# Start-up order, PE warm-up, norm statistics placement and PSUM bank assignment in a two-layer hybrid attention and conv-FFN kernel

A Trainium2 kernel in Tile, reviewed for correctness before it was run.

## The reference

~~~python
import math
import jax, jax.numpy as jnp
from jax import lax
import numpy as np
D_MODEL = 1024
BATCH = 1
SEQ = 512
DEPTH = 2
CHUNK = 64
Q_BLOCK = 128
EPS = 1e-6
NEG = -1e30
FOX_HEADS = 4
FOX_DIM = 64
DIFF_HEADS = 4
DIFF_QK = 64
DIFF_V = 2 * DIFF_QK
MLA_HEADS = 4
MLA_NOPE = 64
MLA_ROPE = 32
MLA_V = 64
MLA_Q_RANK = 256
MLA_KV_RANK = 128
ROPE_THETA = 10000.0
D_FF = 2816
CONV_W = 3
MIX_WIDTH = FOX_HEADS * FOX_DIM + DIFF_HEADS * DIFF_V + MLA_HEADS * MLA_V
IN_SIZES = (FOX_HEADS * FOX_DIM, FOX_HEADS * FOX_DIM, FOX_HEADS * FOX_DIM, FOX_HEADS,
            DIFF_HEADS * 2 * DIFF_QK, DIFF_HEADS * 2 * DIFF_QK, DIFF_HEADS * DIFF_V,
            MLA_Q_RANK, MLA_KV_RANK, MLA_ROPE)
IN_COLS = sum(IN_SIZES)
kernel_name = 'hybrid_fox_diff_mla_convffn'
def rmsnorm(x, g):
    xf = x.astype(jnp.float32)
    y = xf * lax.rsqrt(jnp.mean(xf * xf, axis=-1, keepdims=True) + EPS)
    return (y * g.astype(jnp.float32)).astype(x.dtype)
def to_heads(t, h):
    b, s, _ = t.shape
    return t.reshape(b, s, h, -1).transpose(0, 2, 1, 3)
def merge_heads(t):
    b, h, s, d = t.shape
    return t.transpose(0, 2, 1, 3).reshape(b, s, h * d)
def rope(x, pos):
    half = x.shape[-1] // 2
    inv = 1.0 / (ROPE_THETA ** (jnp.arange(half, dtype=jnp.float32) / half))
    ang = pos[:, None] * inv[None, :]
    cos, sin = jnp.cos(ang), jnp.sin(ang)
    xf = x.astype(jnp.float32)
    x1, x2 = xf[..., :half], xf[..., half:]
    return jnp.concatenate([x1 * cos - x2 * sin, x1 * sin + x2 * cos], axis=-1).astype(x.dtype)
def block_attention(q, k, v, bias_fn, scale):
    b, h, s, _ = q.shape
    dv = v.shape[-1]
    ki = jnp.arange(s)
    def one(blk):
        start = blk * Q_BLOCK
        qb = lax.dynamic_slice_in_dim(q, start, Q_BLOCK, axis=2)
        qi = start + jnp.arange(Q_BLOCK)
        sc = jnp.einsum('bhqd,bhkd->bhqk', qb, k).astype(jnp.float32) * scale
        p = jax.nn.softmax(sc + bias_fn(qi, ki), axis=-1).astype(v.dtype)
        return jnp.einsum('bhqk,bhkd->bhqd', p, v)
    out = lax.map(one, jnp.arange(s // Q_BLOCK))
    return out.transpose(1, 2, 0, 3, 4).reshape(b, h, s, dv)
def chunk_mask(qi, ki):
    return (ki[None, :] // CHUNK) <= (qi[:, None] // CHUNK)
def fox_group(q, k, v, f_logit, f_bias):
    q, k, v = to_heads(q, FOX_HEADS), to_heads(k, FOX_HEADS), to_heads(v, FOX_HEADS)
    logf = jax.nn.log_sigmoid((f_logit + f_bias).astype(jnp.float32))
    cum = jnp.cumsum(logf, axis=1).transpose(0, 2, 1)
    def bias(qi, ki):
        cq = jnp.take(cum, qi, axis=2)
        d = cq[..., :, None] - cum[..., None, :]
        return jnp.where((ki[None, :] <= qi[:, None])[None, None], d, NEG)
    return merge_heads(block_attention(q, k, v, bias, FOX_DIM ** -0.5))
def diff_group(q, k, v, lq1, lk1, lq2, lk2, norm_g, lam_init):
    q, k, v = to_heads(q, DIFF_HEADS), to_heads(k, DIFF_HEADS), to_heads(v, DIFF_HEADS)
    q1, q2 = q[..., :DIFF_QK], q[..., DIFF_QK:]
    k1, k2 = k[..., :DIFF_QK], k[..., DIFF_QK:]
    slopes = 2.0 ** (-8.0 * jnp.arange(1, DIFF_HEADS + 1, dtype=jnp.float32) / DIFF_HEADS)
    def bias(qi, ki):
        dist = jnp.abs(qi[:, None] - ki[None, :]).astype(jnp.float32)
        alibi = -slopes[:, None, None] * dist[None]
        return jnp.where(chunk_mask(qi, ki)[None], alibi, NEG)[None]
    scale = DIFF_QK ** -0.5
    o1 = block_attention(q1, k1, v, bias, scale)
    o2 = block_attention(q2, k2, v, bias, scale)
    lam = (jnp.exp(jnp.sum(lq1.astype(jnp.float32) * lk1.astype(jnp.float32)))
           - jnp.exp(jnp.sum(lq2.astype(jnp.float32) * lk2.astype(jnp.float32))) + lam_init)
    o = o1 - lam.astype(o1.dtype) * o2
    o = rmsnorm(o, norm_g) * (1.0 - lam_init)
    return merge_heads(o)
def mla_group(c_q, c_kv, k_rope_raw, q_norm_g, w_uq, kv_norm_g, w_ukv, pos):
    q = to_heads(rmsnorm(c_q, q_norm_g) @ w_uq, MLA_HEADS)
    q = jnp.concatenate([q[..., :MLA_NOPE], rope(q[..., MLA_NOPE:], pos)], axis=-1)
    kv = to_heads(rmsnorm(c_kv, kv_norm_g) @ w_ukv, MLA_HEADS)
    k_nope, v = kv[..., :MLA_NOPE], kv[..., MLA_NOPE:]
    k_r = rope(k_rope_raw[:, None], pos)
    k = jnp.concatenate([k_nope, jnp.broadcast_to(k_r, k_nope.shape[:3] + (MLA_ROPE,))], axis=-1)
    def bias(qi, ki):
        return jnp.where(chunk_mask(qi, ki), 0.0, NEG)[None, None]
    return merge_heads(block_attention(q, k, v, bias, (MLA_NOPE + MLA_ROPE) ** -0.5))
def causal_dwconv(u, w, b):
    s = u.shape[1]
    up = jnp.pad(u, ((0, 0), (CONV_W - 1, 0), (0, 0)))
    y = b
    for j in range(CONV_W):
        y = y + up[:, j:j + s, :] * w[j]
    return y
def setup_inputs(seed: int = 0) -> dict:
    key = jax.random.key(seed)
    ks = jax.random.split(key, 24)
    n = jax.random.normal
    f32 = jnp.float32
    return {
        'x': n(ks[0], (BATCH, SEQ, D_MODEL), f32),
        'ln1_g': 1.0 + 0.02 * n(ks[1], (DEPTH, D_MODEL), f32),
        'w_in': n(ks[2], (DEPTH, D_MODEL, IN_COLS), f32) * D_MODEL ** -0.5,
        'fgate_b': 2.0 + 0.5 * n(ks[3], (DEPTH, FOX_HEADS), f32),
        'lam_q1': 0.1 * n(ks[4], (DEPTH, DIFF_QK), f32),
        'lam_k1': 0.1 * n(ks[5], (DEPTH, DIFF_QK), f32),
        'lam_q2': 0.1 * n(ks[6], (DEPTH, DIFF_QK), f32),
        'lam_k2': 0.1 * n(ks[7], (DEPTH, DIFF_QK), f32),
        'diff_norm_g': 1.0 + 0.02 * n(ks[8], (DEPTH, DIFF_V), f32),
        'q_norm_g': 1.0 + 0.02 * n(ks[9], (DEPTH, MLA_Q_RANK), f32),
        'w_uq': n(ks[10], (DEPTH, MLA_Q_RANK, MLA_HEADS * (MLA_NOPE + MLA_ROPE)), f32) * MLA_Q_RANK ** -0.5,
        'kv_norm_g': 1.0 + 0.02 * n(ks[11], (DEPTH, MLA_KV_RANK), f32),
        'w_ukv': n(ks[12], (DEPTH, MLA_KV_RANK, MLA_HEADS * (MLA_NOPE + MLA_V)), f32) * MLA_KV_RANK ** -0.5,
        'w_o': n(ks[13], (DEPTH, MIX_WIDTH, D_MODEL), f32) * MIX_WIDTH ** -0.5,
        'ln2_g': 1.0 + 0.02 * n(ks[14], (DEPTH, D_MODEL), f32),
        'w_up': n(ks[15], (DEPTH, D_MODEL, 2 * D_FF), f32) * D_MODEL ** -0.5,
        'conv_w': n(ks[16], (DEPTH, CONV_W, 2 * D_FF), f32) * CONV_W ** -0.5,
        'conv_b': 0.02 * n(ks[17], (DEPTH, 2 * D_FF), f32),
        'w_down': n(ks[18], (DEPTH, D_FF, D_MODEL), f32) * D_FF ** -0.5,
        'final_g': 1.0 + 0.02 * n(ks[19], (D_MODEL,), f32),
    }
def reference(x, ln1_g, w_in, fgate_b, lam_q1, lam_k1, lam_q2, lam_k2, diff_norm_g,
              q_norm_g, w_uq, kv_norm_g, w_ukv, w_o, ln2_g, w_up, conv_w, conv_b,
              w_down, final_g):
    pos = jnp.arange(x.shape[1], dtype=jnp.float32)
    split_points = np.cumsum(IN_SIZES)[:-1].tolist()
    for i in range(DEPTH):
        lam_init = 0.8 - 0.6 * math.exp(-0.3 * i)
        h = rmsnorm(x, ln1_g[i]) @ w_in[i]
        (fq, fk, fv, ff, dq, dk, dv, c_q, c_kv, k_r) = jnp.split(h, split_points, axis=-1)
        o_fox = fox_group(fq, fk, fv, ff, fgate_b[i])
        o_diff = diff_group(dq, dk, dv, lam_q1[i], lam_k1[i], lam_q2[i], lam_k2[i],
                            diff_norm_g[i], lam_init)
        o_mla = mla_group(c_q, c_kv, k_r, q_norm_g[i], w_uq[i], kv_norm_g[i], w_ukv[i], pos)
        x = x + jnp.concatenate([o_fox, o_diff, o_mla], axis=-1) @ w_o[i]
        up = causal_dwconv(rmsnorm(x, ln2_g[i]) @ w_up[i], conv_w[i], conv_b[i])
        g, u = up[..., :D_FF], up[..., D_FF:]
        x = x + (jax.nn.silu(g) * u) @ w_down[i]
    return rmsnorm(x, final_g)
_drawn_inputs = setup_inputs
def setup_inputs(seed=0):
    import zlib
    import numpy as np
    out = dict(_drawn_inputs(seed))
    spreads = {}
    factors = {'diff_norm_g': 3.974,
     'q_norm_g': 8.0,
     'kv_norm_g': 8.0,
     'ln2_g': 2.961,
     'conv_b': 2.958,
     'final_g': 2.838}
    for name, (base, spread) in spreads.items():
        noise = np.random.default_rng([zlib.crc32(name.encode()), seed]).standard_normal(out[name].shape)
        drawn = base * np.exp(spread * noise) if base else spread * noise
        out[name] = __import__('jax').numpy.asarray(drawn.astype(out[name].dtype))
    for name, factor in factors.items():
        out[name] = (out[name] * factor).astype(out[name].dtype)
    return out
~~~

## The kernel before

This version passed the check below.

Parts that the change does not touch are left out, as marked.

~~~python
import math
import numpy as np
import concourse.bass as bass
import concourse.tile as tile
from concourse import mybir
F32 = mybir.dt.float32
F32R = mybir.dt.float32r
AF = mybir.ActivationFunctionType
ALU = mybir.AluOpType
PSUM = bass.MemoryType.PSUM
P = 128
D = 1024
S = 512
DEPTH = 2
NT = S // P
KD = D // P
EPS = 1e-6
NEG = -1e30
FOX_H, DIFF_H, MLA_H = 4, 4, 4
NOPE, ROPE = 64, 32
D_FF = 2816
NFT = D_FF // P
HALF = NFT // 2
TAIL = 3
TMX = 292
PL = 8 + 8 + 2 + 1 + 1 + 3 * 44 + 44 + 4
O_LN1, O_LN2, O_QN, O_KVN, O_DN, O_CW, O_CB, O_FB = 0, 8, 16, 18, 19, 20, 152, 196
NPAR = DEPTH * PL
C_ID, C_TRI, C_ONE, C_CAU, C_COS, C_SIN, C_MLA, C_ALI = 0, 128, 256, 384, 512, 576, 640, 1152
NCST = C_ALI + S
BIG = 3.0e38
HALVES = (slice(0, 64), slice(64, 128))
FM_ORDER = [0, 2, 1, 3, 4, 8, 5, 9, 6, 10, 12, 13, 14, 7, 11]
CUT_AHEAD, CUT_BUFS = 2, 4
WIDTH, SLACK = 2, -1.5
def lam_init_of(l):
    return 0.8 - 0.6 * math.exp(-0.3 * l)
class Plan:
    LAG = {"PE": 0.2, "ACT": 0.13, "DVE": 0.13, "POOL": 0.13}
    def __init__(self):
        self.busy = {e: [] for e in self.LAG}
        self.written, self.used, self.slots = {}, {}, {}
        self.pe = 0.0
    def cost(self, eng, op, out, n, kw):
        if eng == "PE":
            if op == "transpose":
                return 0.109
            if out.dtype == F32 and kw["rhs"].dtype == F32:
                return 0.214
            return max(0.108, n * 0.000418)
        if eng == "ACT":
            extra = sum(not isinstance(kw.get(k, 0.0), (int, float)) for k in ("scale", "bias", "accum_out"))
            return 0.08 + 0.00086 * n + 0.09 * extra
        if eng == "DVE":
            if op == "scalar_tensor_tensor":
                return 0.125 + 0.00105 * n if n > 64 else 0.08
            return 0.065 + (0.00066 if op in ("tensor_scalar", "tensor_copy") else 0.00105) * n
        if kw.get("op") == ALU.pow:
            return 0.15 + 0.2 * n
        return 0.245 + 0.00083 * n if op in ("tensor_scalar", "memset") else 0.1 + 0.0022 * n
    def place(self, eng, ready, cost):
        if eng == "PE":
            start = max(self.pe, ready)
            self.pe = start + cost
            return start + cost
        spans = self.busy[eng]
        spans[:] = [s for s in spans if s[1] > self.pe - 30.0]
        start = ready
# ... lines 69 to 75 left out
    def slot(self, tag):
        names, bufs = self.slots.get(tag, ([], 1))
        return self.used.get(names[-bufs], 0.0) if len(names) >= bufs else 0.0
    def tile(self, tag, bufs, t):
        names, _ = self.slots.setdefault(tag, ([], bufs))
        self.written[t.name] = self.slot(tag), "DVE"
        names.append(t.name)
        return t
    def when(self, tiles):
        return max([0.0] + [sum((e, self.LAG[by])) for e, by in (self.written.get(t.name, (0.0, "DVE")) for t in tiles)])
    def run(self, eng, op, real, args, kw):
        aps = [a for a in args if hasattr(a, "tensor")]
        out = kw.get("out", aps[0] if aps else None)
# ... lines 89 to 137 left out
def build(tc, xT, cst, par, lamv, w_fm, w_dv, w_fx, w_uq, w_ukv, w_o, w_o2, w_up, w_dn, w_dt, fin, out):
# ... lines 139 to 142 left out
    with ctx:
        cp = ctx.enter_context(tc.tile_pool(name="cp", bufs=1))
        ap_ = ctx.enter_context(tc.tile_pool(name="ap", bufs=45))
        vp = ctx.enter_context(tc.tile_pool(name="vp", bufs=4))
        pp = ctx.enter_context(tc.tile_pool(name="pp", bufs=1))
        wp = ctx.enter_context(tc.tile_pool(name="wp", bufs=9))
        up_ = ctx.enter_context(tc.tile_pool(name="up", bufs=2))
        rp = ctx.enter_context(tc.tile_pool(name="rp", bufs=5))
        lp = ctx.enter_context(tc.tile_pool(name="lp", bufs=3))
        sp = ctx.enter_context(tc.tile_pool(name="sp", bufs=6))
        mp = ctx.enter_context(tc.tile_pool(name="mp", bufs=3, space=PSUM))
        qp = ctx.enter_context(tc.tile_pool(name="qp", bufs=2, space=PSUM))
        tp = ctx.enter_context(tc.tile_pool(name="tp", bufs=2, space=PSUM))
        op_ = ctx.enter_context(tc.tile_pool(name="op", bufs=1, space=PSUM))
        def A(shape=(P, S), dt=F32R):
            return ap_.tile(list(shape), dt, name="a", tag="a")
        def V():
            return vp.tile([P, 4, P], F32R, name="v", tag="v")
        def W(shape=(P, S), dt=F32):
            return wp.tile(list(shape), dt, name="w", tag="w")
        def U():
            return plan.tile("u", 2, up_.tile([P, S], F32, name="u", tag="u"))
        def B(qt):
            return plan.tile(f"b{qt}", 1, pp.tile([P, (qt + 1) * P], F32, name=f"b{qt}", tag=f"b{qt}"))
        def R():
            return rp.tile([P, S], F32, name="r", tag="r")
        def small(n, name):
            return sp.tile([P, n], F32, name=name, tag=name, bufs=6 if n <= NT else 2 if n <= 16 else 1)
        def mm_ps():
            return plan.tile("mm", 3, mp.tile([P, S], F32, name="mm", tag="mm"))
        def sc_ps():
            return plan.tile("sc", 2, qp.tile([P, S], F32, name="sc", tag="sc"))
        def at_ps():
            return plan.tile("at", 2, tp.tile([P, S], F32, name="at", tag="at"))
        def o_ps():
            return plan.tile("o", 1, op_.tile([P, S], F32, name="o", tag="o"))
        x = [cp.tile([P, S], F32, name=f"x{j}") for j in range(KD)]
        c_sb = cp.tile([P, NCST], F32, name="c_sb")
        par_sb = cp.tile([P, NPAR], F32, name="par_sb")
        mhalf = cp.tile([P, NT], F32, name="mhalf")
        ones = cp.tile([P, 2], F32, name="ones")
        nc.gpsimd.memset(ones, 1.0)
        nc.gpsimd.memset(mhalf, -0.5)
        nc.scalar.dma_start(par_sb, par)
        warm = small(2, "warm")
        nc.scalar.activation(warm, ones, AF.Copy)
        ident = c_sb[:, C_ID:C_ID + P]
        def col(l, o, j=0):
            k = l * PL + o + j
            return par_sb[:, k:k + 1]
        chunks = []
        for l in range(DEPTH):
            fx = [(w_fx[l, c], (TMX, TMX)) for c in range(4)]
            fm = [(w_fm[l, i], (S, S)) for i in range(15)]
            chunks += fx + fm[0:1] + fm[2:3] + [(w_dv[l, c], (S, S)) for c in range(4)]
            chunks += [fm[i] for i in FM_ORDER[2:13]] + [(w_uq[l], (384, 384))]
            chunks += [fm[i] for i in FM_ORDER[13:]] + [(w_ukv[l], (S,))]
            chunks += [(w_o[l, j], (384, 384)) for j in range(KD)] + [(w_o2[l, c], (S, S)) for c in range(2)]
            for half in range(2):
                chunks += [(w_up[l, ft, gu], (S, S)) for ft in range(half * HALF, (half + 1) * HALF) for gu in range(2)]
                for j in range(KD):
                    if half and l == DEPTH - 1:
                        chunks.append((w_dn[l, j, :, HALF * P:(NFT - TAIL) * P], (S, (HALF - TAIL - 4) * P)))
                        if j % 2 and j // 2 < TAIL:
                            chunks.append((w_dt[j // 2], (S, S)))
                        continue
                    for c0, c1 in ((0, 6), (6, HALF)):
                        k0, n = half * HALF + c0, c1 - c0
                        chunks.append((w_dn[l, j, :, k0 * P:(k0 + n) * P], (384, n * P - 384)))
        raws, ready = {}, []
        pieces = [(i, sum(ws[:b]), w) for i, (_, ws) in enumerate(chunks) for b, w in enumerate(ws)]
        state = {"load": 0, "cut": 0, "use": 0}
        def load():
            src, ws = chunks[state["load"]]
            raw = plan.tile("raw", 3, lp.tile([P, 1024], F32, name="raw", tag="raw"))[:, :sum(ws)]
            plan.written[raw.tensor.name] = plan.written[raw.tensor.name][0] + 3.6, "DVE"
            nc.sync.dma_start(raw, src)
            raws[state["load"]] = raw
            state["load"] += 1
        for j in range(KD):
            nc.sync.dma_start(x[j], xT[j * P:(j + 1) * P, :])
            if j in (0, 2, 4):
                load()
        nc.sync.dma_start(c_sb, cst)
        def ahead():
            while state["cut"] < min(len(pieces), state["use"] + CUT_AHEAD):
                i, off, w = pieces[state["cut"]]
                while state["load"] < min(len(chunks), i + 3):
                    load()
                src = raws[i][:, off:off + w]
                if chunks[i][0].tensor.name == w_dt.tensor.name:
                    hi, lo = A(), A()
                else:
                    hi, lo = (plan.tile(v, CUT_BUFS, lp.tile([P, S], F32R, name=v, tag=v, bufs=CUT_BUFS))[:, :w] for v in ("whi", "wlo"))
                nc.scalar.activation(hi, src, AF.Copy)
                eng = nc.gpsimd if off and chunks[i][0].tensor.name == w_fm.tensor.name else nc.vector
                eng.tensor_tensor(out=lo, in0=src, in1=hi.bitcast(F32), op=ALU.subtract)
                ready.append((hi, lo))
                state["cut"] += 1
        def weights(w, src):
            i, off, n = pieces[state["use"]]
            assert n == w and chunks[i][0].tensor.name == src.tensor.name, (chunks[i], w)
            state["use"] += 1
            ahead()
            return ready[state["use"] - 1]
        def mm3(out, a, b, first, last):
            nc.tensor.matmul(out, lhsT=a[0], rhs=b[0], start=first, stop=False)
            nc.tensor.matmul(out, lhsT=a[0], rhs=b[1], start=False, stop=False)
            nc.tensor.matmul(out, lhsT=a[1], rhs=b[0], start=False, stop=last)
        def sl(pair, *idx):
            return pair[0][idx], pair[1][idx]
        def split(src, rows=P, cols=S, lo_eng=None, scale=None):
            hi = A((rows, cols))
            lo = A((rows, cols))
            if scale is None:
                nc.scalar.activation(hi, src, AF.Copy)
                (lo_eng or nc.vector).tensor_tensor(out=lo, in0=src, in1=hi.bitcast(F32), op=ALU.subtract)
            else:
                nc.scalar.activation(hi, src, AF.Copy, scale=scale)
                nc.vector.scalar_tensor_tensor(out=lo, in0=src, scalar=scale, in1=hi.bitcast(F32), op0=ALU.mult, op1=ALU.subtract)
            return hi, lo
        def inv_rms(sq_tiles, n, name):
            ps = at_ps()
            for t in range(NT):
                nc.tensor.matmul(ps[:, t:t + 1], lhsT=sq_tiles[:, t * P:(t + 1) * P], rhs=ones[:, 0:1], start=True, stop=True)
            return inv_root(ps[:, 0:NT], n, name)
        def inv_root(sums, n, name):
            m = sums.shape[1]
            v = small(NT, "v" + name)[:, :m]
            nc.vector.tensor_scalar(out=v, in0=sums, scalar1=1.0 / n, scalar2=EPS, op0=ALU.mult, op1=ALU.add)
            rs = small(NT, "rs" + name)[:, :m]
            nc.gpsimd.tensor_tensor(out=rs, in0=v, in1=mhalf[:, :m], op=ALU.pow)
            return rs
        def over_partitions(cols):
            ps = at_ps()
            for t in range(NT):
                nc.tensor.transpose(ps[:, t * P:(t + 1) * P], in_=cols[t].broadcast_to([P, P]), identity=ident)
            return ps
        class Norm:
            def __init__(self, g):
                self.g, self.acc, self.xs, self.squares, self.rb = g, None, [], 0, None
            def halves(self, j):
                self.xs.append(split(x[j], scale=self.g(j)))
            def square(self, eng=None):
                j = self.squares
                self.squares += 1
                sq = R() if j == 0 else W()
                nc.scalar.activation(sq, x[j], AF.Square)
                if j == 0:
                    self.acc = sq
                else:
                    (eng or nc.gpsimd).tensor_tensor(out=self.acc, in0=self.acc, in1=sq, op=ALU.add)
            def ready(self, k):
                while len(self.xs) <= min(k, KD - 1):
                    self.halves(len(self.xs))
                    if len(self.xs) > 2:
                        self.square()
            def sums(self):
                while self.squares < KD:
                    self.square()
                self.rs = inv_rms(self.acc, D, "n")
            def spread(self):
                ps = over_partitions([self.rs[:, t:t + 1] for t in range(NT)])
                self.rb = R()
                nc.scalar.activation(self.rb, ps, AF.Copy)
        def scores(q, k, qt):
            n = (qt + 1) * P
            ps = sc_ps()
            mm3(ps[:, :n], sl(q, slice(None), slice(qt * P, (qt + 1) * P)), sl(k, slice(None), slice(0, n)), True, True)
            return ps
        def soft(ps, qt, t, bias, scale):
            n = (qt + 1) * P
            nm = small(1, "nm")
            nc.vector.tensor_tensor_reduce(out=t[:, :n], in0=ps[:, :n], in1=bias, scale=-scale, scalar=BIG, op0=ALU.add, op1=ALU.min, accum_out=nm)
            s = small(1, "ssum")
            nc.scalar.activation(t[:, :n], t[:, :n], AF.Exp, scale=-1.0, bias=nm, accum_out=s)
# ... lines 319 to 321 left out
        def row_tile(qt):
            return plan.tile(f"row{qt}", 2, pp.tile([P, (qt + 1) * P], F32, name=f"row{qt}", tag=f"row{qt}", bufs=2))
        def transposed(rows, kt):
            ps = at_ps()
            n = S - kt * P
            for i in range(NT - kt):
                nc.tensor.transpose(ps[:, i * P:(i + 1) * P], in_=rows[kt + i][:, kt * P:(kt + 1) * P], identity=ident)
            bufs = 2 if kt == 3 else 1
            hi, lo = (plan.tile(f"{v}{kt}", bufs, pp.tile([P, n], F32R, name=f"{v}{kt}", tag=f"{v}{kt}", bufs=bufs)) for v in ("ph", "pl"))
            nc.scalar.activation(hi, ps[:, :n], AF.Copy)
            nc.vector.tensor_tensor(out=lo, in0=ps[:, :n], in1=hi.bitcast(F32), op=ALU.subtract)
            return hi, lo
        class Job:
            def __init__(self, name, gates):
                self.name, self.gates, self.stages, self.at = name, gates, [], 0
            def add(self, fn, needs=lambda: ([], None)):
                self.stages.append((fn, needs))
            def finished(self):
# ... lines 340 to 404 left out
        def lambdas():
            lam_sb = W()
            nc.scalar.dma_start(lam_sb, lamv)
            for l in range(DEPTH):
                e = cp.tile([P, 2], F32, name=f"lame{l}")
# ... lines 410 to 414 left out
                nl = cp.tile([P, 1], F32, name=f"nlam{l}")
                nc.vector.tensor_tensor(out=nl, in0=e[:, 0:1], in1=e[:, 1:2], op=ALU.subtract)
                nc.vector.tensor_scalar(out=nl, in0=nl, scalar1=lam_init_of(l), scalar2=-1.0, op0=ALU.add, op1=ALU.mult)
                gs = cp.tile([P, 1], F32, name=f"dng{l}")
                nc.vector.tensor_scalar(out=gs, in0=col(l, O_DN), scalar1=1.0 - lam_init_of(l), scalar2=None, op0=ALU.mult)
                lam_done.append((nl, gs))
        def attention(l, norm):
# ... lines 422 to 437 left out
            def stacked_queries(i, scale=1.0):
# ... lines 439 to 441 left out
                for m in range(2):
# ... lines 443 to 445 left out
                    if scale == 1.0:
                        nc.vector.tensor_tensor(out=q[other], in0=t[own], in1=q[own].bitcast(F32), op=ALU.subtract)
                    else:
                        nc.vector.scalar_tensor_tensor(out=q[other], in0=t[own], scalar=scale, in1=q[own].bitcast(F32), op0=ALU.mult, op1=ALU.subtract)
                    got[i].append(q)
                yield f"fm{i}"
            def stacked_keys(i):
# ... lines 453 to 455 left out
                for m in range(2):
                    k, lo = A(), A()
                    own, other = HALVES[m], HALVES[1 - m]
                    nc.gpsimd.memset(lo[other].bitcast(F32), 0.0)
                    nc.scalar.activation(k[own], t[own], AF.Copy)
                    nc.vector.tensor_tensor(out=lo[own], in0=t[own], in1=k[own].bitcast(F32), op=ALU.subtract)
                    nc.scalar.activation(k[other], t[own], AF.Copy)
                    got[i].append((k, lo))
                yield f"fm{i}"
            def stacked_tiles(iq, ik):
                return lambda: [*got[iq], *(t for pair in got[ik] for t in pair)]
            def stacked_scores(iq, ik, m):
                def f(qt):
                    n = (qt + 1) * P
                    q, (k, lo) = got[iq][m], got[ik][m]
                    c = slice(qt * P, n)
                    ps = sc_ps()
                    nc.tensor.matmul(ps[:, :n], lhsT=q[:, c], rhs=k[:, :n], start=True, stop=False)
                    nc.tensor.matmul(ps[:, :n], lhsT=q[:, c], rhs=lo[:, :n], start=False, stop=True)
                    return ps
                return f
            def tm(w, width, between=lambda k: None):
                acc = [mm_ps(), mm_ps(), sc_ps(), sc_ps()]
                for k in range(KD):
                    norm.ready(k + 1)
                    hi, lo = weights(width, w)
                    between(k)
                    for t in range(NT):
                        mm3(acc[t][:, :width], sl(xs[k], slice(None), slice(t * P, (t + 1) * P)), (hi, lo), k == 0, k == KD - 1)
                return acc
            def packed_values(s, rs):
                v = V()
                hi = v[:, :, 0:64]
                nc.scalar.activation(hi, s, AF.Copy, scale=rs)
                nc.vector.scalar_tensor_tensor(out=v[:, :, 64:P], in0=s, scalar=rs, in1=hi.bitcast(F32), op0=ALU.mult, op1=ALU.subtract)
                return v
            norm.ready(0)
            acc = tm(w_fx, TMX)
            first = stacked_queries(FM_ORDER[0])
            next(first)
            norm.sums()
            next(first), next(first)
            norm.spread()
            for _ in first:
                pass
            marks[f"fm{FM_ORDER[0]}"] = 0.0
            rs1 = norm.rs
            fv = [packed_values(acc[t][:, 0:256].rearrange("p (h d) -> p h d", h=4), rs1[:, t:t + 1]) for t in range(NT)]
            z = small(NT * 4, "z")
            kr = small(NT * ROPE, "kr")
            for t in range(NT):
                nc.vector.scalar_tensor_tensor(out=z[:, 4 * t:4 * t + 4], in0=acc[t][:, 256:260], scalar=rs1[:, t:t + 1], in1=par_sb[:, l * PL + O_FB:l * PL + O_FB + 4], op0=ALU.mult, op1=ALU.add)
                nc.vector.tensor_scalar(out=kr[:, ROPE * t:ROPE * (t + 1)], in0=acc[t][:, 260:292], scalar1=rs1[:, t:t + 1], scalar2=None, op0=ALU.mult)
            for _ in stacked_keys(FM_ORDER[1]):
                pass
            marks[f"fm{FM_ORDER[1]}"] = 0.0
            nz = NT * 4
            e = small(nz, "e")
            nc.vector.scalar_tensor_tensor(out=e, in0=z, scalar=-1.0, in1=z, op0=ALU.mult, op1=ALU.min)
            nc.scalar.activation(e, e, AF.Exp)
            u = small(nz, "u")
            nc.vector.tensor_scalar(out=u, in0=e, scalar1=1.0, scalar2=None, op0=ALU.add)
            ln = small(nz, "ln")
            nc.scalar.activation(ln, u, AF.Ln)
            d = small(nz, "d")
            nc.vector.scalar_tensor_tensor(out=d, in0=u, scalar=-1.0, in1=e, op0=ALU.add, op1=ALU.subtract)
            ru = small(nz, "ru")
            nc.vector.reciprocal(ru, u)
            nc.vector.tensor_tensor(out=d, in0=d, in1=ru, op=ALU.mult)
            nc.vector.tensor_tensor(out=ln, in0=ln, in1=d, op=ALU.subtract)
            lf = small(nz, "lf")
            nc.vector.scalar_tensor_tensor(out=lf, in0=z, scalar=0.0, in1=ln, op0=ALU.min, op1=ALU.subtract)
            cum = small(nz, "cum")
            cum_ps = at_ps()
            def cumulate(k):
                qt = k - 1
                if not 0 <= qt < NT:
                    return
                for t in range(qt + 1):
                    c = C_TRI if t == qt else C_ONE
                    nc.tensor.matmul(cum_ps[:, 4 * qt:4 * qt + 4], lhsT=c_sb[:, c:c + P], rhs=lf[:, 4 * t:4 * t + 4], start=t == 0, stop=t == qt)
                if qt == NT - 1:
                    nc.vector.tensor_copy(cum, cum_ps[:, 0:nz])
            def rotate(dst, src, cs, sn, shape, name):
                hf = ROPE // 2
                full = (slice(None),) * (len(shape) - 1)
                lo_, hi_ = full + (slice(0, hf),), full + (slice(hf, ROPE),)
                n = 1
                for m in shape[1:]:
                    n *= m
                pat = {4: "p (t h d) -> p t h d", 3: "p (h d) -> p h d"}[len(shape)]
                dims = dict(t=shape[1], h=shape[2]) if len(shape) == 4 else dict(h=shape[1])
                ts = [small(n, f"{name}{i}").rearrange(pat, **dims) for i in range(4)]
                for o, (v, w) in zip(ts, ((lo_, cs), (hi_, sn), (lo_, sn), (hi_, cs))):
                    nc.gpsimd.tensor_tensor(out=o, in0=src[v], in1=w, op=ALU.mult)
                nc.gpsimd.tensor_tensor(out=dst[lo_], in0=ts[0], in1=ts[1], op=ALU.subtract)
                nc.gpsimd.tensor_tensor(out=dst[hi_], in0=ts[2], in1=ts[3], op=ALU.add)
            hf = ROPE // 2
            krr = small(NT * ROPE, "krr")
            cs4, sn4 = (c_sb[:, o:o + NT * hf].rearrange("p (t o d) -> p t o d", t=NT, o=1) for o in (C_COS, C_SIN))
            rotate(krr.rearrange("p (t o d) -> p t o d", t=NT, o=1), kr.rearrange("p (t o d) -> p t o d", t=NT, o=1), cs4, sn4, [P, NT, 1, hf], "ro")
            acc = tm(w_dv, S, cumulate)
            dv = []
            for t in range(NT):
                dv.append(split(acc[t], scale=rs1[:, t:t + 1]))
            if not lam_done:
                lambdas()
            nlam, dng = lam_done[l]
            def latent(i0, n, gcol, name):
                sq_sum, out = None, []
                for j in range(n):
                    yield from fm(i0 + j)
                    t = got[i0 + j]
                    sq = W()
                    nc.scalar.activation(sq, t, AF.Square)
                    if sq_sum is None:
                        sq_sum = sq
                    else:
                        nc.gpsimd.tensor_tensor(out=sq_sum, in0=sq_sum, in1=sq, op=ALU.add)
                    out.append(split(t, scale=col(l, gcol, j)))
                got[name] = out, sq_sum
            def latent_root(name, n):
                out, sq = got[name]
                got[name] = out, inv_rms(sq, n, name)
                yield
            QW = MLA_H * (NOPE + ROPE)
            MD = NOPE + ROPE
            def turned(src, h):
                ps = at_ps()
                for t in range(NT):
                    nc.tensor.transpose(ps[:MD, t * P:(t + 1) * P], in_=src[t][:, h, :], identity=ident)
                return split(ps[:MD, :], rows=MD)
            def cs_of(t):
# ... lines 589 to 620 left out
            def out_first():
                for j in range(KD):
# ... lines 623 to 630 left out
                    nc.vector.tensor_tensor(out=x[j], in0=ps, in1=x[j], op=ALU.add)
            def projections(tiles):
                for i in tiles:
                    if i < 2 or 4 <= i < 8:
# ... lines 635 to 639 left out
            fillers = [(None, f) for f in fillers] + [("fox3", mla_keys()), ("diff3", out_first())]
            def turn_job(src, name):
                job = Job(name, [src, "fm11"])
                got[name] = []
# ... lines 644 to 653 left out
            def halves_mul(vs, h):
# ... lines 655 to 663 left out
                return mul
            def pair_put(key, par, j):
                def put(o):
                    low = U()
# ... lines 668 to 703 left out
            def diff(h):
# ... lines 705 to 720 left out
                def rms():
# ... lines 722 to 724 left out
                    for t in range(NT):
                        c = slice(t * P, (t + 1) * P)
                        nc.tensor.transpose(ps[:, c], in_=of[:, c], identity=ident)
                    for t in range(NT):
                        junk = U()
                        nc.scalar.activation(junk[:, :P], ps[:, t * P:(t + 1) * P], AF.Square, accum_out=v[:, t:t + 1])
                    box[f"drs{h}"] = inv_root(v, P, "d")
                def scale():
# ... lines 733 to 736 left out
                    oT[2 + h] = split(of, scale=dng)
                job.add(rms, lambda: ([box[f"df{h}"]], "at"))
                job.add(scale, lambda: ([box[f"drs{h}"]], "at"))
                return job
            def mla(h):
                pair, par = divmod(h, 2)
                return head_job(f"mla{h}", ["qT", "kT"], [lambda qt: scores(got["qT"][h], got["kT"][h], qt)],
                                lambda: [*got["qT"][h], *got["kT"][h]],
                                lambda qt: c_sb[:, C_MLA + S - (qt + 1) * P:C_MLA + S], MD ** -0.5,
                                halves_mul(lambda: got["mv"], h), pair_put(f"m{pair}", par, 6 + pair), plain)
            jobs = [fox(h) for h in range(FOX_H)] + [diff(h) for h in range(DIFF_H)] + [mla(h) for h in range(MLA_H)]
            weave(jobs, side, fillers, marks)
            for j in range(KD):
                ps = mm_ps()
                if j % 2 == 0:
                    hi, lo = weights(S, w_o2)
                for k in range(2):
                    c = slice((j % 2 * 2 + k) * P, (j % 2 * 2 + k + 1) * P)
                    mm3(ps, (hi[:, c], lo[:, c]), oT[6 + k], k == 0, k == 1)
                nc.vector.tensor_tensor(out=x[j], in0=ps, in1=x[j], op=ALU.add)
                nxt.halves(j)
                nxt.square()
            return nxt
        def ffn(l, norm):
            last = l == DEPTH - 1
            nxt = None if last else Norm(lambda j: col(l + 1, O_LN1, j))
            for half in range(2):
                hT = []
                for ft in range(half * HALF, (half + 1) * HALF):
                    y2, tiles = [], []
                    def raw(ps):
                        for k in range(KD):
                            if k % 4 == 0:
                                hi, lo = weights(S, w_up)
                            c = slice(k % 4 * P, (k % 4 + 1) * P)
                            mm3(ps, (hi[:, c], lo[:, c]), norm.xs[k], k == 0, k == KD - 1)
                            if ft == 0 and k == 3 and len(tiles) == 2:
                                norm.spread()
                    for gu in range(2):
                        if len(tiles) == gu:
                            tiles.append(mm_ps())
                            raw(tiles[-1])
                        if norm.rb is None:
                            norm.sums()
                            tiles.append(mm_ps())
                            raw(tiles[-1])
                        ps = tiles[gu]
                        a = U()
                        nc.vector.tensor_tensor(out=a, in0=ps, in1=norm.rb, op=ALU.mult)
                        y = W()
                        ch = gu * NFT + ft
                        nc.scalar.activation(y, a, AF.Identity, scale=col(l, O_CW, 88 + ch), bias=col(l, O_CB, ch))
                        for s_, o in ((1, 44), (2, 0)):
                            nc.vector.scalar_tensor_tensor(out=y[:, s_:], in0=a[:, :S - s_], scalar=col(l, O_CW, o + ch), in1=y[:, s_:], op0=ALU.mult, op1=ALU.add)
                        y2.append(y)
                    g, u = y2
                    nc.scalar.activation(g, g, AF.Silu)
                    nc.vector.tensor_tensor(out=u, in0=u, in1=g, op=ALU.mult)
                    hT.append(split(u, lo_eng=nc.gpsimd))
                turned_down = last and half == 1
                n, per = (HALF - TAIL, 4) if turned_down else (HALF, 3)
                kept = []
                for j in range(KD):
                    ps = mm_ps()
                    for i in range(n):
                        if i % per == 0:
                            hi, lo = weights(min(per, n - i) * P, w_dn)
                        c = slice(i % per * P, (i % per + 1) * P)
                        mm3(ps, (hi[:, c], lo[:, c]), hT[i], i == 0, i == n - 1)
                    nc.vector.tensor_tensor(out=x[j], in0=ps, in1=x[j], op=ALU.add)
                    if turned_down and j % 2 and j // 2 < TAIL:
                        kept.append([weights(S, w_dt) for _ in range(2)])
                    if half == 1 and not last:
                        nxt.halves(j)
                        nxt.square()
            if last:
                finish(kept, hT[n:])
            return nxt
        def finish(wts, hT):
            g = [A((P, S), F32) for _ in range(2)]
            for c in range(2):
                nc.sync.dma_start(g[c], fin[:, c * S:(c + 1) * S])
            xt = {}
            for c in range(2):
                for t in range(NT):
                    ps = (sc_ps, at_ps)[t % 2]()
                    for j in range(4):
                        nc.tensor.transpose(ps[:, j * P:(j + 1) * P], in_=x[4 * c + j][:, t * P:(t + 1) * P], identity=ident)
                    xt[t, c] = W()
                    nc.scalar.activation(xt[t, c], ps, AF.Copy)
            for t in range(NT):
                ss = small(2, "ss")
                for c in range(2):
                    ps = mm_ps()
                    for i, h in enumerate(hT):
                        mm3(ps, sl(h, slice(None), slice(t * P, (t + 1) * P)), wts[i][c], i == 0, i == TAIL - 1)
                    nc.vector.tensor_tensor(out=xt[t, c], in0=ps, in1=xt[t, c], op=ALU.add)
                    junk = U()
                    nc.scalar.activation(junk, xt[t, c], AF.Square, accum_out=ss[:, c:c + 1])
                    (nc.vector if c else nc.gpsimd).tensor_tensor(out=xt[t, c], in0=xt[t, c], in1=g[c], op=ALU.mult)
                s1 = small(1, "s1")
                nc.vector.tensor_tensor(out=s1, in0=ss[:, 0:1], in1=ss[:, 1:2], op=ALU.add)
                rs = inv_root(s1, D, "f")
                nc.scalar.activation(xt[t, 0], xt[t, 0], AF.Copy, scale=rs)
                nc.sync.dma_start(out[t * P:(t + 1) * P, 0:S], xt[t, 0])
                nc.vector.tensor_scalar(out=xt[t, 1], in0=xt[t, 1], scalar1=rs, scalar2=None, op0=ALU.mult)
                nc.sync.dma_start(out[t * P:(t + 1) * P, S:D], xt[t, 1])
        norm = Norm(lambda j: col(0, O_LN1, j))
        for l in range(DEPTH):
            norm = attention(l, norm)
            norm = ffn(l, norm)
def columns(v):
    v = np.asarray(v)
    return v.reshape(-1, P).T
def kernel(x, ln1_g, w_in, fgate_b, lam_q1, lam_k1, lam_q2, lam_k2, diff_norm_g,
           q_norm_g, w_uq, kv_norm_g, w_ukv, w_o, ln2_g, w_up, conv_w, conv_b,
           w_down, final_g):
    import concourse.bacc as bacc
    from concourse.bass_utils import run_bass_kernel_spmd
    n = np.asarray
    w_in, w_uq, w_ukv, w_o, w_up, w_down = map(n, (w_in, w_uq, w_ukv, w_o, w_up, w_down))
    par = []
    for l in range(DEPTH):
        par += [columns(v) for v in (n(ln1_g)[l], n(ln2_g)[l], n(q_norm_g)[l], n(kv_norm_g)[l], n(diff_norm_g)[l], n(conv_w)[l], n(conv_b)[l])]
        par.append(np.broadcast_to(n(fgate_b)[l], (P, FOX_H)))
    lam = np.concatenate([n(v)[l] for l in range(DEPTH) for v in (lam_q1, lam_k1, lam_q2, lam_k2)])
    def tiles(w, kt):
        L, _, c = w.shape
        return w.reshape(L, kt, P, c // P, P).transpose(0, 3, 2, 1, 4).reshape(L, c // P, P, kt * P)
# ... lines 866 to 870 left out
    arrays = {
        "xT": n(x)[0].T,
        "cst": constants(),
        "par": np.concatenate(par, axis=1),
        "lamv": np.broadcast_to(lam, (P, lam.size)),
        "w_fm": tiles(fm, KD),
# ... lines 877 to 889 left out
    args = {k: nc.dram_tensor(f"in_{k}", v.shape, mybir.dt.from_np(v.dtype), kind="ExternalInput").ap() for k, v in arrays.items()}
    out = nc.dram_tensor("out", (S, D), F32, kind="ExternalOutput").ap()
# ... lines 892 to 896 left out
~~~

## The change

The change shortens the kernel's start and removes stalls around the RMS norms. Only the eight layer-0 norm gains are loaded first; the full parameter and constant tables follow after the first projection, early loads are shared between two queues, and dummy matmuls on a zero tile keep the PE active while data arrives. The additions of the squares, and those weight residues that were on GpSimd, move to VectorE, and the norm sums are placed later so that PE work covers their latency. The FFN runs three raw up-projections before it needs the norm, and the cumulative sum of the forget gates becomes four wide matmuls instead of ten narrow ones.

~~~diff
--- before.py
+++ after.py
@@ -32,8 +32,9 @@
 HALVES = (slice(0, 64), slice(64, 128))
 FM_ORDER = [0, 2, 1, 3, 4, 8, 5, 9, 6, 10, 12, 13, 14, 7, 11]
 CUT_AHEAD, CUT_BUFS = 2, 4
 WIDTH, SLACK = 2, -1.5
+WARM = 8
 def lam_init_of(l):
     return 0.8 - 0.6 * math.exp(-0.3 * l)
 class Plan:
     LAG = {"PE": 0.2, "ACT": 0.13, "DVE": 0.13, "POOL": 0.13}
@@ -177,14 +178,17 @@
         def o_ps():
             return plan.tile("o", 1, op_.tile([P, S], F32, name="o", tag="o"))
         x = [cp.tile([P, S], F32, name=f"x{j}") for j in range(KD)]
         c_sb = cp.tile([P, NCST], F32, name="c_sb")
+        g_sb = cp.tile([P, KD], F32, name="g_sb")
         par_sb = cp.tile([P, NPAR], F32, name="par_sb")
         mhalf = cp.tile([P, NT], F32, name="mhalf")
         ones = cp.tile([P, 2], F32, name="ones")
+        nc.scalar.dma_start(g_sb, par[:, O_LN1:O_LN1 + KD])
+        rest = A()
+        nc.vector.memset(rest.bitcast(F32), 0.0)
         nc.gpsimd.memset(ones, 1.0)
         nc.gpsimd.memset(mhalf, -0.5)
-        nc.scalar.dma_start(par_sb, par)
         warm = small(2, "warm")
         nc.scalar.activation(warm, ones, AF.Copy)
         ident = c_sb[:, C_ID:C_ID + P]
         def col(l, o, j=0):
@@ -211,20 +215,22 @@
                         chunks.append((w_dn[l, j, :, k0 * P:(k0 + n) * P], (384, n * P - 384)))
         raws, ready = {}, []
         pieces = [(i, sum(ws[:b]), w) for i, (_, ws) in enumerate(chunks) for b, w in enumerate(ws)]
         state = {"load": 0, "cut": 0, "use": 0}
-        def load():
+        def load(queue=nc.sync):
             src, ws = chunks[state["load"]]
             raw = plan.tile("raw", 3, lp.tile([P, 1024], F32, name="raw", tag="raw"))[:, :sum(ws)]
             plan.written[raw.tensor.name] = plan.written[raw.tensor.name][0] + 3.6, "DVE"
-            nc.sync.dma_start(raw, src)
+            queue.dma_start(raw, src)
             raws[state["load"]] = raw
             state["load"] += 1
         for j in range(KD):
-            nc.sync.dma_start(x[j], xT[j * P:(j + 1) * P, :])
-            if j in (0, 2, 4):
-                load()
-        nc.sync.dma_start(c_sb, cst)
+            (nc.scalar if j == 1 else nc.sync).dma_start(x[j], xT[j * P:(j + 1) * P, :])
+            if j in (0, 1, 3):
+                load(nc.scalar if j == 1 else nc.sync)
+        idle = o_ps()
+        for _ in range(WARM):
+            nc.tensor.matmul(idle, lhsT=rest[:, :P], rhs=rest, start=True, stop=True)
         def ahead():
             while state["cut"] < min(len(pieces), state["use"] + CUT_AHEAD):
                 i, off, w = pieces[state["cut"]]
                 while state["load"] < min(len(chunks), i + 3):
@@ -234,10 +240,9 @@
                     hi, lo = A(), A()
                 else:
                     hi, lo = (plan.tile(v, CUT_BUFS, lp.tile([P, S], F32R, name=v, tag=v, bufs=CUT_BUFS))[:, :w] for v in ("whi", "wlo"))
                 nc.scalar.activation(hi, src, AF.Copy)
-                eng = nc.gpsimd if off and chunks[i][0].tensor.name == w_fm.tensor.name else nc.vector
-                eng.tensor_tensor(out=lo, in0=src, in1=hi.bitcast(F32), op=ALU.subtract)
+                nc.vector.tensor_tensor(out=lo, in0=src, in1=hi.bitcast(F32), op=ALU.subtract)
                 ready.append((hi, lo))
                 state["cut"] += 1
         def weights(w, src):
             i, off, n = pieces[state["use"]]
@@ -282,25 +287,25 @@
             def __init__(self, g):
                 self.g, self.acc, self.xs, self.squares, self.rb = g, None, [], 0, None
             def halves(self, j):
                 self.xs.append(split(x[j], scale=self.g(j)))
-            def square(self, eng=None):
+            def square(self):
                 j = self.squares
                 self.squares += 1
                 sq = R() if j == 0 else W()
                 nc.scalar.activation(sq, x[j], AF.Square)
                 if j == 0:
                     self.acc = sq
                 else:
-                    (eng or nc.gpsimd).tensor_tensor(out=self.acc, in0=self.acc, in1=sq, op=ALU.add)
+                    nc.vector.tensor_tensor(out=self.acc, in0=self.acc, in1=sq, op=ALU.add)
             def ready(self, k):
                 while len(self.xs) <= min(k, KD - 1):
                     self.halves(len(self.xs))
-                    if len(self.xs) > 2:
-                        self.square()
+            def squares_to(self, n):
+                while self.squares < n:
+                    self.square()
             def sums(self):
-                while self.squares < KD:
-                    self.square()
+                self.squares_to(KD)
                 self.rs = inv_rms(self.acc, D, "n")
             def spread(self):
                 ps = over_partitions([self.rs[:, t:t + 1] for t in range(NT)])
                 self.rb = R()
@@ -473,10 +478,10 @@
                     nc.tensor.matmul(ps[:, :n], lhsT=q[:, c], rhs=k[:, :n], start=True, stop=False)
                     nc.tensor.matmul(ps[:, :n], lhsT=q[:, c], rhs=lo[:, :n], start=False, stop=True)
                     return ps
                 return f
-            def tm(w, width, between=lambda k: None):
-                acc = [mm_ps(), mm_ps(), sc_ps(), sc_ps()]
+            def tm(w, width, banks, between=lambda k: None):
+                acc = [bank() for bank in banks]
                 for k in range(KD):
                     norm.ready(k + 1)
                     hi, lo = weights(width, w)
                     between(k)
@@ -489,13 +494,17 @@
                 nc.scalar.activation(hi, s, AF.Copy, scale=rs)
                 nc.vector.scalar_tensor_tensor(out=v[:, :, 64:P], in0=s, scalar=rs, in1=hi.bitcast(F32), op0=ALU.mult, op1=ALU.subtract)
                 return v
             norm.ready(0)
-            acc = tm(w_fx, TMX)
+            acc = tm(w_fx, TMX, (sc_ps, sc_ps, o_ps, mm_ps), lambda k: norm.squares_to(max(0, k - 3)))
+            if l == 0:
+                nc.sync.dma_start(par_sb, par)
+                nc.sync.dma_start(c_sb, cst)
             first = stacked_queries(FM_ORDER[0])
+            next(first), norm.squares_to(KD)
+            next(first), next(first)
+            norm.sums()
             next(first)
-            norm.sums()
-            next(first), next(first)
             norm.spread()
             for _ in first:
                 pass
             marks[f"fm{FM_ORDER[0]}"] = 0.0
@@ -527,16 +536,14 @@
             nc.vector.scalar_tensor_tensor(out=lf, in0=z, scalar=0.0, in1=ln, op0=ALU.min, op1=ALU.subtract)
             cum = small(nz, "cum")
             cum_ps = at_ps()
             def cumulate(k):
-                qt = k - 1
-                if not 0 <= qt < NT:
+                if k != 5:
                     return
-                for t in range(qt + 1):
-                    c = C_TRI if t == qt else C_ONE
-                    nc.tensor.matmul(cum_ps[:, 4 * qt:4 * qt + 4], lhsT=c_sb[:, c:c + P], rhs=lf[:, 4 * t:4 * t + 4], start=t == 0, stop=t == qt)
-                if qt == NT - 1:
-                    nc.vector.tensor_copy(cum, cum_ps[:, 0:nz])
+                nc.tensor.matmul(cum_ps[:, 0:nz], lhsT=c_sb[:, C_TRI:C_TRI + P], rhs=lf, start=True, stop=False)
+                for t in range(1, NT):
+                    nc.tensor.matmul(cum_ps[:, 4 * t:nz], lhsT=c_sb[:, C_ONE:C_ONE + P], rhs=lf[:, 0:nz - 4 * t], start=False, stop=t == NT - 1)
+                nc.vector.tensor_copy(cum, cum_ps[:, 0:nz])
             def rotate(dst, src, cs, sn, shape, name):
                 hf = ROPE // 2
                 full = (slice(None),) * (len(shape) - 1)
                 lo_, hi_ = full + (slice(0, hf),), full + (slice(hf, ROPE),)
@@ -553,9 +560,9 @@
             hf = ROPE // 2
             krr = small(NT * ROPE, "krr")
             cs4, sn4 = (c_sb[:, o:o + NT * hf].rearrange("p (t o d) -> p t o d", t=NT, o=1) for o in (C_COS, C_SIN))
             rotate(krr.rearrange("p (t o d) -> p t o d", t=NT, o=1), kr.rearrange("p (t o d) -> p t o d", t=NT, o=1), cs4, sn4, [P, NT, 1, hf], "ro")
-            acc = tm(w_dv, S, cumulate)
+            acc = tm(w_dv, S, (mm_ps, mm_ps, sc_ps, sc_ps), cumulate)
             dv = []
             for t in range(NT):
                 dv.append(split(acc[t], scale=rs1[:, t:t + 1]))
             if not lam_done:
@@ -754,34 +761,33 @@
                     c = slice((j % 2 * 2 + k) * P, (j % 2 * 2 + k + 1) * P)
                     mm3(ps, (hi[:, c], lo[:, c]), oT[6 + k], k == 0, k == 1)
                 nc.vector.tensor_tensor(out=x[j], in0=ps, in1=x[j], op=ALU.add)
                 nxt.halves(j)
-                nxt.square()
             return nxt
         def ffn(l, norm):
             last = l == DEPTH - 1
             nxt = None if last else Norm(lambda j: col(l + 1, O_LN1, j))
+            made = {}
+            def raw(ft, gu, bank=mm_ps, between={}):
+                ps = made[ft, gu] = bank()
+                for k in range(KD):
+                    if k % 4 == 0:
+                        hi, lo = weights(S, w_up)
+                    c = slice(k % 4 * P, (k % 4 + 1) * P)
+                    mm3(ps, (hi[:, c], lo[:, c]), norm.xs[k], k == 0, k == KD - 1)
+                    if k in between:
+                        between[k]()
+            raw(0, 0, sc_ps, {3: lambda: norm.squares_to(4), 7: lambda: norm.squares_to(KD)})
+            raw(0, 1, sc_ps)
+            raw(1, 0, mm_ps, {1: norm.sums, 6: norm.spread})
             for half in range(2):
                 hT = []
                 for ft in range(half * HALF, (half + 1) * HALF):
-                    y2, tiles = [], []
-                    def raw(ps):
-                        for k in range(KD):
-                            if k % 4 == 0:
-                                hi, lo = weights(S, w_up)
-                            c = slice(k % 4 * P, (k % 4 + 1) * P)
-                            mm3(ps, (hi[:, c], lo[:, c]), norm.xs[k], k == 0, k == KD - 1)
-                            if ft == 0 and k == 3 and len(tiles) == 2:
-                                norm.spread()
+                    y2 = []
                     for gu in range(2):
-                        if len(tiles) == gu:
-                            tiles.append(mm_ps())
-                            raw(tiles[-1])
-                        if norm.rb is None:
-                            norm.sums()
-                            tiles.append(mm_ps())
-                            raw(tiles[-1])
-                        ps = tiles[gu]
+                        if (ft, gu) not in made:
+                            raw(ft, gu)
+                        ps = made[ft, gu]
                         a = U()
                         nc.vector.tensor_tensor(out=a, in0=ps, in1=norm.rb, op=ALU.mult)
                         y = W()
                         ch = gu * NFT + ft
@@ -840,9 +846,9 @@
                 nc.scalar.activation(xt[t, 0], xt[t, 0], AF.Copy, scale=rs)
                 nc.sync.dma_start(out[t * P:(t + 1) * P, 0:S], xt[t, 0])
                 nc.vector.tensor_scalar(out=xt[t, 1], in0=xt[t, 1], scalar1=rs, scalar2=None, op0=ALU.mult)
                 nc.sync.dma_start(out[t * P:(t + 1) * P, S:D], xt[t, 1])
-        norm = Norm(lambda j: col(0, O_LN1, j))
+        norm = Norm(lambda j: g_sb[:, j:j + 1])
         for l in range(DEPTH):
             norm = attention(l, norm)
             norm = ffn(l, norm)
 def columns(v):
~~~

## The check

The check is the build for the chip, then a run in the instruction-level simulator with its race detector on. The run must end, and the outputs must be finite and agree with the reference within bounds. The ways it can end:

A. it passes
B. a data race: two accesses to the same memory (SBUF, PSUM or DRAM) that nothing orders, a PSUM bank conflict among them
C. a semaphore race: a wait that different increments can meet, or an increment or clear that is not ordered with a wait and can change what the wait sees
D. deadlock or hang: instructions wait on each other for ever, whether the build finds the cycle, the simulator stops, or the run times out
E. NaN or inf turns up in an output or on the way
F. wrong values: finite, but they differ from the reference by more than the check allows
G. a read of memory that was never written or still holds another tile's data, or an access out of bounds
H. the build refuses the kernel: no space, an operand or instruction that the hardware rules do not allow, or a check of the builder such as low-precision accumulation
I. the chip stops the program with an error

## The review, before the run

**Late constants.** `par_sb` and `c_sb` are now written after `tm(w_fx, ...)` in layer 0.
- Inside that `tm`, the visible readers are `split(x[j], scale=self.g(j))`, the squares and the weight cuts. Layer 0 gains come from `g_sb`, which has its own DMA.
- The first use of `ident` is in `norm.spread()`; the first uses of `par_sb` are the `z` bias and later `col` calls. All follow the DMAs in program order, so Tile orders them.
- On the sync queue, the weight loads ahead of the two DMAs wait for `raw` slots, and cutting weights frees those without `c_sb`.

**Warm-up.** `rest` is fully zeroed, and all eight matmuls use `start=True, stop=True` on `idle`.
- `idle` is never read and is released after its last matmul. The next user of the single `o` slot is `acc[2]`, also written by PE.
- `rest` holds one of 45 `a` slots briefly.
- An F32 memset through a bitcast feeding an F32R matmul already exists in `stacked_keys` (`lo[other]`). There the other half of the tile is written as F32R, so the precedent is close but not exact.

**Banks.** Pools take 3+2+2+1 = 8 banks.
- `tm(w_fx)` takes two `sc`, one `o` and one `mm`, leaving two `mm` for the query and key projections. All four accumulators are read by `fv`, `z` and `kr` before `tm(w_dv)` asks for two `mm` and two `sc`.
- `raw(0,0)` and `raw(0,1)` hold both `sc` banks and `raw(1,0)` holds one `mm`. The norm work inside uses only `at`. The loop reads them after `norm.rb` exists, so there is no slot cycle.

**Cumulative sum.** The first matmul writes TRI·lf to columns 0:16 with `start=True`.
- For t = 1..3, `cum_ps[:, 4 * t:nz]` adds ONE·`lf[:, 0:nz - 4 * t]`. Block b thus gains blocks b−1 down to 0, which is the old result.
- The PSUM page of the Trainium skill says a matmul without the first flag adds where the written bit is set. Every later column was set by the first matmul.
- The last matmul, which carries the `stop`, writes only columns 12:16. That page also reports `last_mm` has no observable effect, and the group is finished before `tensor_copy`.
- `k != 5` leaves exactly one execution per layer.

**Norm bookkeeping.**
- Layer 0 attention makes squares 0–3 at k = 4..7 and the rest after the first `next(first)`, before `sums`.
- Layer 1 arrives with eight squares from the FFN tail, so `squares_to` does nothing.
- For the FFN norm, the squares finish in `raw(0,0)`, before `sums` at k=1 and `spread` at k=6 of `raw(1,0)`. `x[j]` changes only in the later down projection.
- The `R` count is unchanged.

**Weight order.** The raw calls consume (0,0), (0,1), (1,0), then (1,1) in the loop. This matches `chunks`, and `weights` asserts width and tensor. Loads stay at three before cutting begins.

**Signatures.** Both visible `tm` calls pass `banks`. No visible caller passes `eng` to `square`.

**Space.** `g_sb` adds 32 bytes per partition, which is negligible.

**Least trusted place.** Four `next(first)` calls now precede `norm.spread()`, where there were three. If the projection generator evacuated PSUM with `norm.rb` during the fourth step, `rb` would be None and the build would stop. The generator body is not shown. A yield after every two of eight k steps gives four yields before evacuation, which fits both the old and new placements. A yield after every k step also fits.

**Numerics.** The same fp32 additions move between engines, and the hi/lo splits are unchanged.

Chances: A 85%, B 2%, C 1%, D 3%, E 1%, F 2%, G 2%, H 4%, I 0%.
Forecast: A.

## The result

The version passed the check. It also gave the right result on a Trainium2 chip.

## Which parts matter

Each of these was run through the same check:

- the change without its part at lines 215 to 226 (from `def load():`) of the kernel before: passed the check

## Why

The version passed, and it also gave the right result on a Trainium2 chip. One further run dropped the part at `def load():`, which covers the queue split, the new load positions, the removal of the early `c_sb` load and the warm-up matmuls. That run passed too, so the rest of the change does not lean on that part. No run isolates any other part. The slips below were not run.

**Late tables.** Before the two late DMAs, the visible code of layer 0 needs only the eight norm gains from these tables. They come from `g_sb`, used through `norm = Norm(lambda j: g_sb[:, j:j + 1])`. The DMAs `nc.sync.dma_start(par_sb, par)` and `nc.sync.dma_start(c_sb, cst)` stand ahead of every visible reader of those tables, the first of which are `ident` in `norm.spread()`, the gate bias in `z`, and the cosine columns for `rotate`. Tile therefore orders each read after its load. Keeping `col(0, O_LN1, j)` in that `Norm` would have read `par_sb` before any write. Placing the `c_sb` DMA after `norm.spread()` would have done the same to `ident`.

**Cumulative sum.** The first matmul writes columns 0:16 with `start=True`. Step t then adds `lf[:, 0:nz - 4 * t]` into `cum_ps[:, 4 * t:nz]`. Block b receives its triangular term and then blocks b−1 down to 0, the same terms as the ten old matmuls gave, added in the reverse order. The later steps use `start=False`, so they add where the first matmul set the written bits. With `start=True` on them, the chip would have overwritten the sums in columns 4:16. With `lf[:, 4 * t:nz]` as the operand, each block after the first would have added its own total instead of those of its predecessors.

**Held banks in the FFN.** `raw(0, 0, sc_ps, ...)` and `raw(0, 1, sc_ps)` come first and hold both `sc` banks until the loop multiplies by `norm.rb`. `raw(1, 0, mm_ps, {1: norm.sums, 6: norm.spread})` comes next, and its norm work takes only `at` banks, so it can finish and release the holders. Had the first two calls used the two `at` banks, they would have been the holders. `norm.sums`, later in the code, would have waited for a bank freed only after `norm.rb` existed.

**Weight order.** The calls run (0,0), (0,1), (1,0), and the loop adds (1,1). This is the order of the `w_up` chunks. The assert in `weights` compares only width and tensor name, so swapping two of these calls would have built and produced wrong numbers.

**Norm statistics.** `squares_to` counts up to a total, so it never squares a tile twice. Layer 0 does squares 0 to 3 during k = 4..7 of the first projection and the other four before `norm.sums()`. Layer 1 arrives with eight. For the FFN norm, all eight are done at k = 7 of `raw(0, 0)`, before the down projection changes any `x[j]`.

**Warm-up.** `rest` is fully set by `nc.vector.memset(rest.bitcast(F32), 0.0)`. `idle` is never read, and its single `o` bank goes next to `acc[2]`, another PE output. The pass shows that the build accepts an F32 memset feeding F32R matmuls.

**The generator.** Four `next(first)` calls now precede `norm.spread()`. The part of the body that runs the projection is left out, but the pass shows that it yields at least four times and does not fail on a missing `rb` before then. Apart from the closing `yield f"fm{i}"`, where it yields remains unknown.

The evidence does not settle whether the change is faster.

## On a chip

The chip run agreed, so what a simulator pass leaves open here is mainly speed. The Trainium skill's page "TensorE: Matmul & The Clock Gate" says the array clock rises after about 3.4 µs of activity, and its cold spacing of 426.7 ns at N = 512 puts eight such matmuls at about that length. The window is free-running, though, and nothing shown measures whether these F32R matmuls on a zero tile raise the clock.

## The review in hindsight

The forecast was right. The deciding step was to trace each moved load to its first reader and each held bank to its release: `g_sb` for the early gains, `sc` and `mm` for the three raw projections, and `at` alone for the norm work inside them.

The place given least trust, the fourth `next(first)`, depended on a body left out above. The review said so and could only list yield patterns that fit; the pass closed the question. The F32-to-F32R precedent, called "close but not exact", was closed the same way.

Two steps are thinner than they read. "The same fp32 additions move between engines" leaves out the cumulative sum, whose terms are now added in the reverse order; the run passed with that. "This matches `chunks`, and `weights` asserts width and tensor" is true, but every `w_up` piece shares one width and tensor, so the assert protects nothing among these calls. Only the comparison of call order with `chunks` does.

## What to carry to other kernels

When a table load is moved later, list every reader between the old and new positions and check that each has another source. When a result is held in PSUM until a statistic is ready, check that computing the statistic needs no bank that the held results occupy. When one opening matmul covers a wide region and later ones add to parts of it, check that only the first sets `start`, because a second would clear the written bits of the whole bank in the quadrants it touches.
